# A change to a kernel

A Trainium2 kernel in raw Bass. Each change is traced through the code before it is run; then its result is given, and at the end why.

## The inputs

From the reference program:

~~~python
D_MODEL = 1024
BATCH = 1
SEQ = 512
DEPTH = 2
DEC_BATCH = 8
DEC_SEQ = 8
PAST_LEN = 4096
PAGE_SIZE = 128
H_RET = 4
DK_RET = D_MODEL // 8
DV_RET = D_MODEL // 4
D_RET_QK = H_RET * DK_RET
D_RET_V = H_RET * DV_RET
RET_CHUNK = 128
ROPE_BASE = 10000.0
D_LRU = D_MODEL
N_LRU_BLOCKS = 8
LRU_BLOCK = D_LRU // N_LRU_BLOCKS
CONV_W = 4
RG_C = 8.0
D_FF = 4 * D_MODEL
NORM_EPS = 1e-6
GN_EPS = 1e-5
D_IN = 2 * D_RET_QK + 2 * D_RET_V + 2 * D_LRU + 2 * D_MODEL
kernel_name = 'hybrid_retention_rglru_adaln_step'
_drawn_inputs = setup_inputs
def setup_inputs(seed: int = 0) -> dict:
    key = jax.random.key(seed)
    ks = jax.random.split(key, 32)
    f32 = jnp.float32
    def nrm(k, shape, scale):
        return jax.random.normal(k, shape, f32) * scale
    u = jax.random.uniform(ks[20], (DEPTH, D_LRU), f32, 0.9, 0.999)
    a0 = u ** (1.0 / RG_C)
    lru_lambda = jnp.log(a0) - jnp.log1p(-a0)
    return {
        'x_prompt': nrm(ks[0], (BATCH, SEQ, D_MODEL), 1.0),
        'x_sample': nrm(ks[1], (DEC_BATCH, DEC_SEQ, D_MODEL), 1.0),
        'c_prompt': nrm(ks[2], (BATCH, D_MODEL), 1.0),
        'c_sample': nrm(ks[3], (DEC_BATCH, D_MODEL), 1.0),
        'state_ret': nrm(ks[4], (DEPTH, DEC_BATCH, H_RET, DK_RET, DV_RET), 0.5),
        'state_lru': nrm(ks[5], (DEPTH, DEC_BATCH, D_LRU), 0.5),
        'state_conv': nrm(ks[6], (DEPTH, DEC_BATCH, CONV_W - 1, D_LRU), 1.0),
        'w_ada': nrm(ks[7], (DEPTH, D_MODEL, 6 * D_MODEL), 0.5 * D_MODEL ** -0.5),
        'b_ada': nrm(ks[8], (DEPTH, 6 * D_MODEL), 0.01),
        'norm1_g': 1.0 + nrm(ks[9], (DEPTH, D_MODEL), 0.02),
        'norm2_g': 1.0 + nrm(ks[10], (DEPTH, D_MODEL), 0.02),
        'w_in': nrm(ks[11], (DEPTH, D_MODEL, D_IN), D_MODEL ** -0.5),
        'w_proj_ret': nrm(ks[12], (DEPTH, D_RET_V, D_MODEL), D_RET_V ** -0.5),
        'w_proj_lru': nrm(ks[13], (DEPTH, D_LRU, D_MODEL), D_LRU ** -0.5),
        'w_out': nrm(ks[14], (DEPTH, D_MODEL, D_MODEL), D_MODEL ** -0.5),
        'conv_w': nrm(ks[15], (DEPTH, CONV_W, D_LRU), CONV_W ** -0.5),
        'conv_b': nrm(ks[16], (DEPTH, D_LRU), 0.01),
        'w_rg_a': nrm(ks[17], (DEPTH, N_LRU_BLOCKS, LRU_BLOCK, LRU_BLOCK), LRU_BLOCK ** -0.5),
        'b_rg_a': nrm(ks[18], (DEPTH, D_LRU), 0.01),
        'w_rg_x': nrm(ks[19], (DEPTH, N_LRU_BLOCKS, LRU_BLOCK, LRU_BLOCK), LRU_BLOCK ** -0.5),
        'b_rg_x': nrm(ks[21], (DEPTH, D_LRU), 0.01),
        'lru_lambda': lru_lambda,
        'w_mlp1': nrm(ks[22], (DEPTH, D_MODEL, D_FF), D_MODEL ** -0.5),
        'w_mlp2': nrm(ks[23], (DEPTH, D_FF, D_MODEL), D_FF ** -0.5),
        'final_g': 1.0 + nrm(ks[24], (D_MODEL,), 0.02),
    }
def setup_inputs(seed=0):
    import zlib
    import numpy as np
    out = dict(_drawn_inputs(seed))
    spreads = {}
    factors = {'norm2_g': 4.523, 'b_rg_a': 38.392, 'b_rg_x': 8.0, 'final_g': 8.224}
    for name, (base, spread) in spreads.items():
        noise = np.random.default_rng([zlib.crc32(name.encode()), seed]).standard_normal(out[name].shape)
        drawn = base * np.exp(spread * noise) if base else spread * noise
        out[name] = __import__('jax').numpy.asarray(drawn.astype(out[name].dtype))
    for name, factor in factors.items():
        out[name] = (out[name] * factor).astype(out[name].dtype)
    return out
~~~

## The kernel

This version passes the check below. Parts that the changes do not touch are left out, as marked.

~~~python
from contextlib import ExitStack
import numpy as np
import concourse.bass as bass
from concourse import mybir
F32 = mybir.dt.float32
F32R = mybir.dt.float32r
ALU = mybir.AluOpType
ACT = mybir.ActivationFunctionType
DM, SEQ, DEPTH, DB, DS, PAST = 1024, 512, 2, 8, 8, 4096
HEADS, DK, DV, CHUNK = 4, 128, 256, 128
GELU_CUBE = 0.044715
NORM_EPS, GN_EPS, DEC_W = 1e-6, 1e-5, 4
KT = DM // 128
COLS = 32
HALVES = 64
HALF_P, HALF_S = SEQ // 2, DB * DS // 2
HALF = HALF_P + HALF_S
TOK = 2 * HALF
GROUPS = 1 + DB
# ... lines 20 to 22 left out
ADA_PAIRS = ADA_GROUPS // 2
PAIR = 16
ADA_ORDER = ((0, 1), (0, 0), (0, 2), (0, 4), (0, 3), (0, 5), (1, 1), (1, 0), (1, 2), (1, 4), (1, 3), (1, 5))
ADA_JOINT = {1: 8, 2: 16, 3: 20}
# ... lines 27 to 32 stand in the diff
AT_Q, AT_K, AT_V = 0, 4, 8
AT_MA, AT_G, AT_XL, AT_GL, _, AT_MB, AT_LRU, AT_OUT = (16 + 8 * n for n in range(8))
AT_MLP = AT_OUT + 8
QUARTERS = 4
LAYER_TILES = AT_MLP + QUARTERS * 16
STREAM = DEPTH * LAYER_TILES + 4
_off = {}
_n = 0
for _name, _w in (("ident", 128), ("mean", 128), ("strips", 96), ("pick", 128), ("cos", TOK), ("sin", TOK), ("qdec", HEADS * (CHUNK + DS)), ("mask", HEADS * CHUNK),
# ... lines 42 to 50 left out
        self.eng, self.sem, self.base, self.n = eng, sem, base, 0
# ... lines 52 to 63 left out
def build(nc, stream, ada_in, x_in, c_in, small_in, fg_in, h0_in, conv_in, wrg_in, state_in, const_in,
          y_out, ret_p_out, lru_out, conv_out, ret_s_out):
    ctx = ExitStack()
    with ctx:
        at = [(nc.sbuf_base + 31) // 32 * 32]
        def place(name, shape, dt=F32, offset=None):
            size = int(np.prod(shape[1:])) * 4
            if offset is None:
                offset = at[0]
                at[0] += (size + 31) // 32 * 32
                assert at[0] <= nc.sbuf_usable_end, (name, at[0])
            t = nc.alloc_sbuf_tensor_at(name, shape, dt, offset=offset)
            offs[name] = offset
            return t
        offs = {}
        raw = place("raw", [128, 4, 1024])
        weight_h = place("weight_h", [128, 2, 1024], F32R)
        weight_l = place("weight_l", [128, 2, 1024], F32R)
# ... lines 82 to 84 left out
        b_hi = place("b_hi", [128, KT, TOK], F32R)
        b_lo = place("b_lo", [128, KT, TOK], F32R)
        mix = place("mix", [128, KT, TOK])
        qk = place("qk", [128, KT, TOK])
        o_t = place("o_t", [128, KT, TOK], F32, offs["b_hi"])
        tmp = place("tmp", [128, 8, TOK])
# ... lines 91 to 100 left out
        x_part = place("x_part", [128, 2, NB_S], F32, offs["side"] + 4096)
# ... lines 102 to 120 left out
        fg = place("fg", [128, KT])
        lru_c = place("lru_c", [128, DEPTH * KT, GROUPS])
        conv_c = place("conv_c", [128, DEPTH * KT, GROUPS, 3])
        ada = place("ada", [128, 6 * KT, GROUPS])
# ... lines 125 to 127 left out
        c_act = place("c_act", [128, KT, COLS + PAIR])
        sp_pos = place("sp_pos", [128, DEPTH * KT])
        sp_neg = place("sp_neg", [128, DEPTH * KT])
        half_ba = place("half_ba", [128, DEPTH * KT])
        half_bx = place("half_bx", [128, DEPTH * KT])
        bst = place("bst", [128, 2, 6])
        mv = place("mv", [128, 2, 2])
        gstd = place("gstd", [128, 2])
# ... lines 136 to 141 stand in the diff
        cos = cst("cos").rearrange("p (a b) -> p a b", a=2)
        sin = cst("sin").rearrange("p (a b) -> p a b", a=2)
        qdec = cst("qdec").rearrange("p (h t) -> p h t", h=HEADS)
        mask = cst("mask").rearrange("p (h t) -> p h t", h=HEADS)
        mask_s = cst("mask_s", NB_S).rearrange("p (h t) -> p h t", h=HEADS)
        kdm = cst("kdm", NB_S).rearrange("p (h t) -> p h t", h=HEADS)
        kdec, cdec, cdec_s = cst("kdec"), cst("cdec"), cst("cdec_s")
        ident, mean_w, strips, pick = cst("ident"), cst("mean"), cst("strips"), cst("pick")
        acc = [ctx.enter_context(nc.psum_tensor(f"acc{n}", [128, 2, 512], F32)) for n in range(2)]
        misc = ctx.enter_context(nc.psum_tensor("misc", [128, 4, 512], F32))
        def sem(name):
            return ctx.enter_context(nc.semaphore(name))
        raw_loaded = [sem(f"raw_loaded{n}") for n in range(4)]
        h_split, l_split, tile_done, acc_free = sem("h_split"), sem("l_split"), sem("tile_done"), sem("acc_free")
# ... lines 156 to 158 left out
        x_loaded, tables_loaded, act_squares = sem("x_loaded"), sem("tables_loaded"), sem("act_squares")
# ... lines 160 to 164 left out
        ada_turned, ada_out_ready, ada_ready, scales_ready = sem("ada_turned"), sem("ada_out_ready"), sem("ada_ready"), sem("scales_ready")
        squares_ready, square_chain, mean_ready, std_ready = sem("squares_ready"), sem("square_chain"), sem("mean_ready"), sem("std_ready")
        rstd_ready, xn_ready, h_rounded, h_ready = sem("rstd_ready"), sem("xn_ready"), sem("h_rounded"), sem("h_ready")
# ... lines 168 to 179 left out
        conv_chain, conv_kept = sem("conv_chain"), sem("conv_kept")
        wrg_loaded = [sem(f"wrg_loaded{n}") for n in range(2)]
        gates_ready, gates_read, r_ready, a_ready, e_ready, e_root = sem("gates_ready"), sem("gates_read"), sem("r_ready"), sem("a_ready"), sem("e_ready"), sem("e_root")
        lru_chain, cube_ready, gelu_tanh, gelu_ready = (
            sem("lru_chain"), sem("cube_ready"), sem("gelu_tanh"), sem("gelu_ready"))
        lru_u_ready, scans_done, y_ready, y_rounded = sem("lru_u_ready"), sem("scans_done"), sem("y_ready"), sem("y_rounded")
# ... lines 186 to 191 stand in the diff
        def carry(eng):
            eng.sem_inc(waited, 1)
        start_at_1 = {
            "dve": (x_mlp, x_mixed, qk_ready, conv_kept, lru_u_ready, scans_done, y_ready, gelu_ready, s_ready),
# ... lines 196 to 199 left out
        std, rstd = qk[:, 0, 0:HALF], qk[:, 0, HALF:TOK]
        spread_p, spread_s = misc[:, 0:2, 0:HALF_P], misc[:, 0:2, HALF_P:HALF]
        def samples(tile):
            return tile[:].rearrange("p k (a c) -> p k a c", a=2)[:, :, :, HALF_P:HALF]
        def tmp_s(n):
            return samples(tmp) if n % 2 else h_s[:].rearrange("p k (a c) -> p k a c", a=2)
        def by_sample(tile):
# ... lines 207 to 212 stand in the diff
            return row.rearrange("p (a b) -> p a b", a=2)
        def lru_rows(m):
            return [lru_t[:, q, :] for q in (m % 2, 2 + m % 2, 4 + m % 2, 6, 7)]
        block = ctx.enter_context(nc.Block())
        @block.sync
        def _(sp):
            def load(t, slot):
                sp.dma_start(raw[:, slot, :], stream[bass.ds(t, 1)].rearrange("o p n -> (o p) n")).then_inc(raw_loaded[slot], 16)
            def load_range(lay, first, count):
                with sp.Fori(0, count // 4) as i:
                    for j in range(4):
                        sp.wait_ge(l_split, lay * LAYER_TILES + i * 4 + (first + j + 1))
                        load(lay * LAYER_TILES + i * 4 + (first + j + 4), j)
            def load_ada(n, before):
                for j in range(4):
                    sp.wait_ge(ada_used, before * 4 + j + 1)
                    sp.dma_start(ada_raw[j][:], ada_in[n * 4 + j]).then_inc(ada_loaded[j], 16)
            def load_into(n, slots, loaded):
                for j in range(4):
                    sp.dma_start(slots[j][:], ada_in[n * 4 + j]).then_inc(loaded[j], 16)
            def load_step(lay, t):
                sp.wait_ge(l_split, lay * LAYER_TILES + (t + 1))
                if t >= AT_V:
                    sp.wait_ge(tile_done, lay * LAYER_TILES + (t + 1))
# ... lines 237 to 241 left out
            sp.dma_start(const[:, NFIRST:NCONST], const_in[:, NFIRST:NCONST]).then_inc(tables_loaded, 16)
            for lay in range(DEPTH):
# ... lines 244 to 255 left out
                sp.wait_ge(m_split, lay * KT + KT)
# ... lines 257 to 261 left out
                if lay == 0:
                    for qt in range(QUARTERS):
                        for t in range(16):
                            sp.wait_ge(l_split, qt * 16 + (AT_MLP + t + 1))
                            load(qt * 16 + (AT_MLP + t + 4), t % 4)
# ... lines 267 to 269 left out
                            if qt == QUARTERS - 1 and t == 10:
                                load_into(ADA_JOINT[2] + 2, first_raw[4], first_loaded[4])
                                load_into(ADA_JOINT[2] + 3, first_raw[3], first_loaded[3])
                                load_into(ADA_JOINT[2] + 1, two_raw, two_loaded)
# ... lines 274 to 282 stand in the diff
            for one_more in start_at_1["act"]:
                act.sem_inc(one_more, 1)
            act.dma_start(tmp[:, 0, 0:KT * GROUPS], c_in).then_inc(c_loaded, 16)
            act.dma_start(small[:], small_in).then_inc(small_loaded, 16)
# ... lines 287 to 292 left out
            A(c_sig, c_raw, ACT.Sigmoid).then_inc(setup_act, 1)
# ... lines 294 to 296 left out
            A(e_abs, lam, ACT.Abs).then_inc(setup_act, 1)
            act.wait_ge(setup_act, 2)
            A(e_neg, tmp[:, 3, 0:16], ACT.Exp, scale=-1.0).then_inc(setup_act, 1)
# ... lines 300 to 303 left out
            def split_h(lay, off, i, j):
                act.wait_ge(tile_done, lay * LAYER_TILES + i * 4 + (off + j + 1))
                act.wait_ge(raw_loaded[(j + 2) % 4], lay * (LAYER_TILES * 4) + i * 16 + 16 * (off // 4 + (j + 2) // 4 + 1))
                A(weight_h[:, j % 2, :], raw[:, (j + 2) % 4, :], ACT.Copy).then_inc(h_split, 1)
            def copied(lay, off, i, j):
                act.wait_ge(acc_free, lay * LAYER_TILES + i * 4 + (off + j + 3))
            def ada_row_out(p):
                act.wait_ge(ada_used, p * 8 + 8)
                A(ada_row[:], misc[:, 2 + p % 2, :], ACT.Copy).then_inc(ada_copied, 1)
            def ada_sum_out(p):
                act.wait_ge(ada_turned, p + 1)
                act.wait_ge(ada_ready, p + 2)
                pair = misc[:, 2 + p % 2, 0:384].rearrange("p (q c) -> p q c", q=4)[:, :, 0:2 * PAIR].rearrange("p q (g c) -> p g q c", g=2)
                A(ada_sum[:].rearrange("p (g q) c -> p g q c", g=2), pair[:, :, :, 0:GROUPS], ACT.Copy).then_inc(ada_out_ready, 1)
            def square_last(n):
                act.wait_ge(squares_ready, n + 1)
                A(qk[:, 1, :], x[:, KT - 1, :], ACT.Square).then_inc(act_squares, 1)
            def norm_std(n):
                act.wait_ge(mean_ready, n + 1)
                A(std, misc[:, 0, 0:HALF], ACT.Sqrt, bias=eps_n[:]).then_inc(std_ready, 1)
            def scale_tile(m, scale):
                A(prompt(one(tmp, m)), prompt(one(x, m)), ACT.Identity, scale=column(scale, m)).then_inc(scaled, 1)
            def load_root_table():
                A(gstd[:, 0:1], eps_n[:], ACT.Sqrt)
            def high(n, shift_at):
                for m in range(KT):
                    act.wait_ge(xn_ready, n * 9 + (m + 2 if n and m else m + 1))
                    A(prompt(one(h_hi, m)), prompt(one(tmp, m)), ACT.Identity, bias=column(ada, m + shift_at)).then_inc(h_rounded, 1)
                    if m == 0:
                        act.wait_ge(xn_ready, n * 9 + (2 if n else 9))
                        A(samples(h_hi), tmp_s(n), ACT.Copy).then_inc(h_rounded, 1)
            def joint(n, scale, shift_at):
# ... lines 336 to 341 left out
                act.wait_ge(ada_ready, NORM_SHIFT[n] + 2)
# ... lines 343 to 346 left out
            for lay in range(DEPTH):
# ... lines 348 to 442 left out
                for m in range(KT):
# ... lines 444 to 454 left out
                    A(taps[:, 0:TAPS], strip[:, 0:TAPS], ACT.Identity, scale=small[:, lay, S_CW + m:S_CW + m + 1],
                      bias=small[:, lay, S_CB + m:S_CB + m + 1]).then_inc(tap_ready, 1)
# ... lines 457 to 466 left out
                def decay(m):
# ... lines 468 to 472 left out
                    A(t3, t0, ACT.Exp, scale=sp_neg[:, lm:lm + 1]).then_inc(a_ready, 1)
                def gate_root(m):
                    _, t0, _, _, _ = lru_rows(m)
                    act.wait_ge(e_ready, lay * 8 + m + 1)
                    A(t0, t0, ACT.Sqrt, scale=0.25).then_inc(e_root, 1)
                def gelu_square(m):
                    g = lru_rows(m)[0]
                    a = acc[0][:, :, 0:HALF]
                    act.wait_ge(y_ready, lay * 8 + max(m - 1, 0) + 1)
                    act.wait_ge(conv_kept, lay * 8 + 8 + 1)
                    act.wait_ge(acc_free, lay * LAYER_TILES + (AT_GL + 2 * m + 2))
                    A(halves(side[:, m % 2, 0:TOK]), a, ACT.Square)
                    A(halves(g), a, ACT.Copy).then_inc(acc_free, 1)
                def gelu_root(m):
                    act.wait_ge(cube_ready, lay * 8 + m + 1)
                    A(side[:, m % 2, 0:TOK], side[:, m % 2, 0:TOK], ACT.Tanh, scale=0.7978845608028654 * GELU_CUBE).then_inc(gelu_tanh, 1)
# ... lines 489 to 500 left out
                with act.Fori(0, 2) as i:
                    for j in range(4):
                        n, m = lay * 8 + i * 4 + j, i * 4 + j
                        split_h(lay, AT_MB, i, j)
                        act.wait_ge(y_ready, lay * 8 + 8 + 1)
                        A(one(tmp, m), acc[j % 2][:, :, 0:HALF], ACT.Sigmoid).then_inc(mb_sig, 1)
                        A(one(b_hi, m), one(qk, m), ACT.Copy).then_inc(y_rounded, 1)
                for m in range(KT):
                    split_h(lay, AT_LRU, 0, m)
                    act.wait_ge(m_ready, lay * 8 + m + 1)
                    A(one(h_hi, m), one(mix, m), ACT.Copy).then_inc(m_rounded, 1)
# ... lines 512 to 520 left out
                joint(2 * lay + 1, scale2, 3 * KT)
                def ada_in_mlp(qt, t):
                    if qt == 0 and t == 2:
                        ada_sum_out(ADA_JOINT[2 * lay + 1] // 2 + 1)
                    if lay == 0 and qt % 2 and t == 3:
# ... lines 526 to 531 stand in the diff
                        ada_in_mlp(qt, m)
                        act.wait_ge(u_ready, lay * 32 + qt * 8 + m + 1)
                        A(one(b_hi, m), tmp[:, 2 + m % 2, :].rearrange("p (a b) -> p a b", a=2), ACT.Copy).then_inc(u_rounded, 1)
# ... lines 535 to 541 stand in the diff
                            if lay == 0:
                                scale_tile(m - 1, scale1)
                            else:
# ... lines 545 to 563 stand in the diff
            for j in range(4):
                act.wait_ge(raw_loaded[j], 16 * (STREAM // 4))
        @block.vector
        def _(dve):
            V = nc.vector
            dve.sem_inc(acc_free, 2)
            for one_more in start_at_1["dve"]:
# ... lines 571 to 576 stand in the diff
            c_raw, c_sig = (tmp[:, n, 0:KT * GROUPS].rearrange("p (k c) -> p k c", k=KT) for n in range(2))
            V.tensor_tensor(c_act[:, :, PAIR:PAIR + GROUPS], c_raw, c_sig, ALU.mult).then_inc(setup_dve, 1)
            V.memset(q_sm[:], 0.0)
            V.memset(p_ms[:], 0.0)
            dve.wait_ge(setup_act, 3)
            lam = small[:, :, S_LAM:S_LAM + KT]
            e, d, s, s2, p, rl = (tmp[:, 4, 16 * n:16 * n + 16] for n in range(6))
# ... lines 584 to 601 left out
            last.then_inc(squares_ready, 1)
            def first_split(t):
                dve.wait_ge(raw_loaded[t], 16)
                V.tensor_copy(weight_h[:, t, :], raw[:, t, :]).then_inc(h_split, 1)
                dve.wait_ge(h_split, t + 1)
                V.tensor_tensor(weight_l[:, t, :], raw[:, t, :], weight_h[:, t, :].bitcast(F32), ALU.subtract).then_inc(l_split, 1)
            def split_l(lay, off, i, j):
                dve.wait_ge(h_split, lay * LAYER_TILES + i * 4 + (off + j + 3))
                V.tensor_tensor(weight_l[:, j % 2, :], raw[:, (j + 2) % 4, :], weight_h[:, j % 2, :].bitcast(F32), ALU.subtract).then_inc(l_split, 1)
            def done(lay, off, i, j):
                dve.wait_ge(tile_done, lay * LAYER_TILES + i * 4 + (off + j + 1))
            def copied(lay, off, i, j):
                dve.wait_ge(acc_free, lay * LAYER_TILES + i * 4 + (off + j + 3))
            def root(n):
                dve.wait_ge(std_ready, n + 1)
                V.reciprocal(rstd, std).then_inc(rstd_ready, 1)
            def scale_samples(n, source, scale):
                V.tensor_tensor(by_sample(tmp), by_sample(source), to_samples(scale), ALU.mult).then_inc(s_scaled, 1)
            def shift_samples(n, shift_at):
                dst = tmp_s(n).rearrange("p k a (b t) -> p k a b t", t=DS)
                V.tensor_tensor(dst, by_sample(tmp), to_samples(ada[:, shift_at:shift_at + KT, :]), ALU.add).then_inc(xn_ready, 1)
            def low(n, shift_at):
                dve.wait_ge(h_rounded, n * 9 + 2)
                V.tensor_tensor(samples(h_lo), tmp_s(n), samples(h_hi).bitcast(F32), ALU.subtract).then_inc(h_ready, 1)
                for m in range(KT):
                    dve.wait_ge(h_rounded, n * 9 + (m + 2 if m else 1))
                    V.scalar_tensor_tensor(prompt(one(h_lo, m)), prompt(one(tmp, m)), column(ada, m + shift_at), prompt(one(h_hi, m)).bitcast(F32),
                                           ALU.add, ALU.subtract).then_inc(h_ready, 1)
# ... lines 630 to 647 left out
            for lay in range(DEPTH):
# ... lines 649 to 792 left out
                def scans(m):
# ... lines 794 to 800 left out
                    first = lambda b: sample(b).rearrange("p a (b t) -> p a b t", t=DS)[:, :, :, 0]
# ... lines 802 to 826 left out
                for m in range(KT):
# ... lines 828 to 832 left out
                    V.tensor_tensor(one(mix, m), acc[1][:, :, 0:HALF], one(mix, m), ALU.mult).then_inc(acc_free, 1)
# ... lines 834 to 839 left out
                with dve.Fori(0, 2) as i:
                    for j in range(4):
# ... lines 842 to 845 left out
                        V.tensor_tensor(one(b_lo, m), one(qk, m), one(b_hi, m).bitcast(F32), ALU.subtract).then_inc(acc_free, 1)
                def merge(m):
                    done(lay, AT_LRU, 0, m)
                    V.tensor_tensor(one(tmp, m), acc[m % 2][:, :, 0:HALF], one(tmp, m), ALU.mult).then_inc(acc_free, 1)
                    copied(lay, AT_LRU, 0, m)
                    V.tensor_tensor(one(mix, m), one(mix, m), one(tmp, m), ALU.add).then_inc(m_ready, 1)
                def split_merged(m):
                    dve.wait_ge(m_rounded, lay * 8 + m + 1)
                    V.tensor_tensor(one(h_lo, m), one(mix, m), one(h_hi, m).bitcast(F32), ALU.subtract).then_inc(m_split, 1)
# ... lines 855 to 860 left out
                def gated_add(j, m, gate_at, base, signal, left):
                    dve.wait_ge(signal, left + 1)
                    a = acc[j % 2][:, :, 0:HALF]
                    gate = ada[:, bass.ds(m + gate_at, 1), 0:1].rearrange("p o q -> p (o q)")
                    gs = ada[:, bass.ds(m + gate_at, 1), 1:GROUPS].rearrange("p o (a b) -> p (o a) b", a=2).unsqueeze(3).to_broadcast([128, 2, 4, DS])
                    V.scalar_tensor_tensor(prompt(one(x, m)), prompt(a), gate, prompt(one(x, m)), ALU.mult, ALU.add)
                    ts = x_part[:, j % 2, :]
                    V.tensor_tensor(ts.rearrange("p (a b t) -> p a b t", a=2, t=DS), sample(a).rearrange("p a (b t) -> p a b t", t=DS), gs, ALU.mult).then_inc(acc_free, 1)
                    base()
                    xs = sample(one(x, m))
                    V.tensor_tensor(xs, xs, ts.rearrange("p (a b) -> p a b", a=2), ALU.add).then_inc(signal, 1)
                dve.wait_ge(ada_ready, ADA_ORDER.index((lay, 4)) + 1 + 2)
# ... lines 873 to 881 left out
                for qt in range(QUARTERS):
                    with dve.Fori(0, 2) as i:
                        for j in range(4):
                            n, m = lay * 32 + qt * 8 + i * 4 + j, i * 4 + j
                            done(lay, AT_MLP, qt * 4 + i, j)
                            V.tensor_scalar(tmp[:, j % 2, :].rearrange("p (a b) -> p a b", a=2), acc[j % 2][:, :, 0:HALF], 0.0, None, ALU.max).then_inc(acc_free, 1)
                            split_l(lay, AT_MLP, qt * 4 + i, j)
                            dve.wait_ge(u_rounded, n + 1)
                            V.tensor_tensor(one(b_lo, m), tmp[:, 2 + j % 2, :].rearrange("p (a b) -> p a b", a=2), one(b_hi, m).bitcast(F32), ALU.subtract).then_inc(u_split, 1)
# ... lines 891 to 908 stand in the diff
            def sum_squares(wait, chain, between=None):
                for m in range(KT - 1):
                    if m == 5 and between is not None:
                        between()
                    wait(m)
                    if m == 0:
                        G.tensor_tensor(qk[:, 0, :], x[:, m, :], x[:, m, :], ALU.mult).then_inc(square_chain, 1)
                        continue
                    G.tensor_tensor(qk[:, 1, :], x[:, m, :], x[:, m, :], ALU.mult).then_inc(square_chain, 1)
                    pool.wait_ge(square_chain, chain + m * 2)
                    G.tensor_tensor(qk[:, 0, :], qk[:, 0, :], qk[:, 1, :], ALU.add).then_inc(square_chain, 1)
                    pool.wait_ge(square_chain, chain + m * 2 + 1)
                pool.sem_inc(squares_ready, 1)
            def add_bias(p):
                at_layer, seg = ADA_ORDER[p]
                pool.wait_ge(ada_out_ready, p + 1)
                bias = small[:, bass.ds(at_layer, 1), seg * KT:(seg + 1) * KT].rearrange("p o q -> p (o q)").unsqueeze(2).to_broadcast([128, KT, GROUPS])
                G.tensor_tensor(ada[:, seg * KT:(seg + 1) * KT, :], ada_sum[:], bias, ALU.add).then_inc(ada_ready, 1)
            pool.sem_inc(ada_ready, 2)
# ... lines 928 to 930 left out
            for lay in range(DEPTH):
# ... lines 932 to 960 left out
                def gate_head(h):
                    pool.wait_ge(s_o_t_ready, lay * 4 + h + 1 + 1)
                    for m in (2 * h, 2 * h + 1):
                        pool.wait_ge(acc_free, lay * LAYER_TILES + (AT_G + m + 3))
                        G.tensor_tensor(one(tmp, m), one(tmp, m), one(o_t, m), ALU.mult).then_inc(g_gated, 1)
# ... lines 966 to 970 left out
                pool.wait_ge(acc_free, lay * LAYER_TILES + (AT_LRU + 2))
# ... lines 972 to 974 left out
                for qt in range(QUARTERS):
                    for j in range(8):
                        pool.wait_ge(acc_free, lay * LAYER_TILES + qt * 16 + (AT_MLP + j + 3))
                        G.tensor_tensor(tmp[:, 2 + j % 2, :], tmp[:, j % 2, :], tmp[:, j % 2, :], ALU.mult).then_inc(u_ready, 1)
                        if qt == 0 and j == 2:
                            add_bias(ADA_JOINT[2 * lay + 1] // 2 + 1)
                        if lay == 0 and qt % 2 and j == 6:
                            add_bias((ADA_MLP + qt) // 2)
                    if qt == QUARTERS - 1:
# ... lines 984 to 993 stand in the diff
            for one_more in start_at_1["pe"]:
                pe.sem_inc(one_more, 1)
            def stream_tile(lay, off, i, j, rhs_hi, rhs_lo, ready=None):
                pe.wait_ge(l_split, lay * LAYER_TILES + i * 4 + (off + j + 1))
                pe.wait_ge(acc_free, lay * LAYER_TILES + i * 4 + (off + j + 1))
                for k in range(KT):
                    if ready is not None:
                        ready(k)
                    wh = weight_h[:, j % 2, k * 128:(k + 1) * 128]
                    wl = weight_l[:, j % 2, k * 128:(k + 1) * 128]
# ... lines 1004 to 1006 left out
                last.then_inc(tile_done, 1)
# ... lines 1008 to 1013 left out
            def mean_square(n):
                pe.wait_ge(squares_ready, n + 1)
                for h in range(2):
                    rows, cols = strips_of(h)
                    M(misc[rows, 0, 0:HALF], mean_w[:, 0:HALVES], qk[:, 0, cols], start=True, stop=False)
                pe.wait_ge(act_squares, KT // 2 + n)
                for h in range(2):
                    rows, cols = strips_of(h)
                    last = M(misc[rows, 0, 0:HALF], mean_w[:, 0:HALVES], qk[:, 1, cols], start=False, stop=True)
                last.then_inc(mean_ready, 1)
            def spread_root(n):
                pe.wait_ge(rstd_ready, n + 1)
                for h in range(2):
                    rows, _ = strips_of(h)
                    last = M(misc[:, h, 0:HALF], pick[rows, :], rstd[rows, :], start=True, stop=True)
                last.then_inc(spread, 1)
            def first_mean():
                pe.wait_ge(squares_ready, 1)
                pe.wait_ge(act_squares, KT // 2)
                for m in range(KT):
                    for h in range(2):
                        rows, cols = strips_of(h)
                        last = M(misc[rows, 0, 0:HALF], mean_w[:, 0:HALVES], qk[:, m, cols], start=(m == 0), stop=(m == KT - 1))
                last.then_inc(mean_ready, 1)
            def first_pair(lay, off, n):
                pe.wait_ge(l_split, lay * LAYER_TILES + off + 2)
                pe.wait_ge(acc_free, lay * LAYER_TILES + off + 2)
# ... lines 1041 to 1061 left out
            for lay in range(DEPTH):
# ... lines 1063 to 1118 left out
                def v_chunk(j, c):
                    first, last_k = j % 4 == 0, j % 4 == 3
# ... lines 1121 to 1123 left out
                    for kk in range(2):
                        k = 2 * (j % 4) + kk
                        wh, wl = (w[:, j % 2, kk * 512:(kk + 1) * 512] for w in (weight_h, weight_l))
# ... lines 1127 to 1195 left out
                def sample_updates(n, first, v_cols):
                    for q in range(2):
                        for half in range(2):
                            rows = slice(COLS * half, COLS * (half + 1))
# ... lines 1200 to 1227 left out
                def gates(m):
                    n = lay * 8 + m
                    pe.wait_ge(conv_kept, n + 1 + 1)
# ... lines 1231 to 1253 left out
                        turn((ADA_MLP + qt) // 2)
                for qt in range(QUARTERS):
                    if qt == 0:
                        first_pair(lay, AT_MLP, 2 * lay + 1)
# ... lines 1258 to 1268 stand in the diff
        a, b = _off[name]
        value = np.asarray(value, np.float32)
        t[:value.shape[0], a:b] = value.reshape(value.shape[0], -1)
    half = DK // 2
    inv = np.float32(10000.0) ** (-np.arange(half, dtype=np.float32) / np.float32(half))
    pos_p = np.arange(SEQ, dtype=np.float32).reshape(2, HALF_P)
    pos_s = np.tile(np.float32(PAST) + np.arange(DS, dtype=np.float32), DB).reshape(2, HALF_S)
# ... lines 1276 to 1286 left out
    tok = np.arange(NB_S)
    diff = tok[None, :] - tok[:, None]
    same = (tok[None, :] // DS == tok[:, None] // DS) & (diff >= 0)
    put("mask_s", np.where(same[:, None], np.exp(np.maximum(diff, 0)[:, None] * log_g[None, :, None]), 0.0))
    own = tok[:, None] // DS % (DB // 2) == np.arange(DB // 2)[None, :]
    put("kdm", own[:, None, :] * np.exp((DS - 1.0 - tok % DS)[:, None, None] * log_g[None, :, None]))
    put("kdec", np.exp((CHUNK - 1.0 - idx)[:, None] * log_g[None]))
    put("cdec", np.broadcast_to(np.exp(CHUNK * log_g), (128, HEADS)))
# ... lines 1295 to 1301 stand in the diff
    return w.reshape(KT, 128, -1, 128).transpose(2, 1, 0, 3).reshape(-1, 128, 1024)
def token_major(w):
    return w.reshape(4, 2, 128, 2, 512).transpose(3, 0, 2, 1, 4).reshape(-1, 128, 1024)
def ada_tiles(w):
    return w.reshape(4, 2, 128, ADA_GROUPS, 512).transpose(3, 0, 2, 1, 4).reshape(-1, 128, 1024)
def per_feature(a):
    a = np.moveaxis(a, -1, 0)
    return np.ascontiguousarray(np.moveaxis(a.reshape((KT, 128) + a.shape[1:]), 0, 1))
def behind_prompt(a):
    return np.ascontiguousarray(np.concatenate([np.zeros_like(a[:, :, :1]), a], axis=2))
def kernel(**inputs):
# ... lines 1313 to 1329 left out
    xs = per_feature(a["x_sample"].reshape(NB_S, DM)).reshape(128, KT, 2, HALF_S)
# ... lines 1331 to 1334 left out
    arrays = {
        "stream": stream,
        "ada_in": w_ada,
        "x_in": np.ascontiguousarray(np.concatenate([xp, xs], axis=3).reshape(128, KT, TOK)),
        "c_in": np.ascontiguousarray(per_feature(np.concatenate([a["c_prompt"], a["c_sample"]])).reshape(128, KT * GROUPS)),
        "small_in": np.ascontiguousarray(small.transpose(2, 0, 1)),
        "fg_in": np.ascontiguousarray(a["final_g"].reshape(KT, 128).T),
        "h0_in": behind_prompt(a["state_lru"].reshape(DEPTH, DB, KT, 128).transpose(3, 0, 2, 1).reshape(128, DEPTH * KT, DB)),
        "conv_in": behind_prompt(a["state_conv"].reshape(DEPTH, DB, 3, KT, 128).transpose(4, 0, 3, 1, 2).reshape(128, DEPTH * KT, DB, 3)),
        "wrg_in": np.concatenate([w_rg, w_rg[:2]]),
        "state_in": a["state_ret"],
# ... lines 1346 to 1352 stand in the diff
    ins = [nc.dram_tensor(n, v.shape, F32, kind="ExternalInput").ap() for n, v in arrays.items()]
# ... lines 1354 to 1360 stand in the diff
    return (rows(y[..., :HALF_P]).reshape(1, SEQ, DM), rows(y[..., HALF_P:]).reshape(DB, DS, DM),
            np.asarray(r["ret_p_out"]).reshape(DEPTH, 1, HEADS, DK, DV), lru[:, :1], conv[:, :1],
            np.asarray(r["ret_s_out"]), lru[:, 1:], conv[:, 1:])
~~~

## The check

Each version is built for the chip and then run in the instruction-level simulator with its race detector on. The run must end, and the outputs must be finite and agree with the reference within bounds. A version can fail by a data race, a semaphore race, a deadlock, NaN or inf, wrong values, a read of memory that it has not written, or a refusal by the build. The simulator fills memory that was never written with NaN and refuses most reads of bytes that still belong to an earlier tile.

## Change 1, to the kernel above

~~~diff
--- before.py
+++ after.py
@@ -27,6 +27,8 @@
 ADA_MLP = 12
 NORM_SHIFT = [ADA_ORDER.index(pair) + 1 for pair in ((0, 0), (0, 3), (1, 0), (1, 3))]
 NB_S = DB * DS
+STRIPS = 4
+PART = HALF // STRIPS
 PAD = DEC_W - 1
 STRIP = PAD + SEQ + DB * (PAD + DS)
 TAPS = STRIP - PAD
@@ -136,6 +138,8 @@
         grs = place("grs", [128, 2])
         eps_n = place("eps_n", [128, 1])
         eps_g = place("eps_g", [128, 1])
+        eps_q = place("eps_q", [128, 1])
+        y_half = place("y_half", [128, 2, KT, HALF], F32, offs["mix"])
         def cst(name, rows=128):
             a, b = _off[name]
             return const[0:rows, a:b]
@@ -186,6 +190,7 @@
         mb_sig, m_ready, m_rounded, m_split = sem("mb_sig"), sem("m_ready"), sem("m_rounded"), sem("m_split")
         gate_chain, x_mixed, x_mlp = sem("gate_chain"), sem("x_mixed"), sem("x_mlp")
         u_ready, u_rounded, u_split = sem("u_ready"), sem("u_rounded"), sem("u_split")
+        half_done, x_last, last_chain = sem("half_done"), sem("x_last"), sem("last_chain")
         y_done, y_rest, stored, waited = sem("y_done"), sem("y_rest"), sem("stored"), sem("waited")
         scaled, s_scaled, spread, spread_kept = sem("scaled"), sem("s_scaled"), sem("spread"), sem("spread_kept")
         c_cleared, strip_ready, hist_ready = sem("c_cleared"), sem("strip_ready"), sem("hist_ready")
@@ -207,6 +212,14 @@
             return samples(tile).rearrange("p k a (b t) -> p k a b t", t=DS)
         def to_samples(rows):
             return rows[:, :, 1:GROUPS].rearrange("p k (a b) -> p k a b", a=2).unsqueeze(4).to_broadcast([128, KT, 2, DB // 2, DS])
+        def half_cols(h):
+            return slice(h * HALF, (h + 1) * HALF)
+        def last_std(h):
+            return qk[:, 2, 2 * h * PART:(2 * h + 1) * PART]
+        def last_rstd(h):
+            return qk[:, 2, (2 * h + 1) * PART:(2 * h + 2) * PART]
+        def strips_of_half(tile):
+            return tile.rearrange("p (q c) -> p q c", q=STRIPS)
         def column(tile, m):
             return tile[:, m:m + 1, 0:1].rearrange("p o a -> p (o a)")
         def halves(row):
@@ -274,9 +287,9 @@
                                 load_ada(ADA_JOINT[2], ADA_JOINT[2] - 1)
                 else:
                     load_range(lay, AT_MLP, LAYER_TILES - AT_MLP)
-            for m in range(0, KT, 2):
-                sp.wait_ge(y_done if m < 6 else y_rest, m + 1 if m < 6 else m - 5)
-                sp.dma_start(y_out[:, m, :], tmp[:, m, :]).then_inc(stored, 16)
+            for h, m, ready, count in ((0, 0, y_done, 2), (0, 4, y_rest, 2), (0, 2, y_done, 4), (0, 6, y_rest, 4), (1, 0, y_done, 6), (1, 4, y_done, 10)):
+                sp.wait_ge(ready, count)
+                sp.dma_start(y_out[:, h, m:m + 2, :], y_half[:, h, m:m + 2, :]).then_inc(stored, 16)
         @block.scalar
         def _(act):
             A = nc.scalar.activation
@@ -526,6 +539,11 @@
                         ada_row_out((ADA_MLP + qt) // 2)
                     if lay == 0 and qt % 2 and t == 4:
                         ada_sum_out((ADA_MLP + qt) // 2)
+                if lay == DEPTH - 1:
+                    act.wait_ge(y_ready, DEPTH * 8 + 1)
+                    act.wait_ge(conv_kept, DEPTH * 8 + 1)
+                    act.dma_start(lru_out, lru_c[:]).then_inc(stored, 16)
+                    act.dma_start(conv_out, conv_c[:]).then_inc(stored, 16)
                 for qt in range(QUARTERS):
                     for m in range(8):
                         split_h(lay, AT_MLP, qt * 4, m)
@@ -535,7 +553,8 @@
                     if qt == QUARTERS - 1 and lay == 0:
                         act.wait_ge(scales_ready, 2 * lay + 3)
                     for m in range(8):
-                        split_h(lay, AT_MLP + 8, qt * 4, m)
+                        if m < 6 or qt < QUARTERS - 1 or lay == 0:
+                            split_h(lay, AT_MLP + 8, qt * 4, m)
                         ada_in_mlp(qt, 8 + m)
                         if qt == QUARTERS - 1 and m:
                             act.wait_ge(x_mlp, lay * 32 + qt * 8 + m + 1)
@@ -545,19 +564,31 @@
                                 A(tmp[:, m - 1, :], x[:, m - 1, :], ACT.Identity, scale=fg[:, m - 1:m]).then_inc(scaled, 1)
                             if m == 5:
                                 load_root_table()
-                act.wait_ge(x_mlp, lay * 32 + 32 + 1)
-            square_last(2 * DEPTH)
-            A(tmp[:, KT - 1, :], x[:, KT - 1, :], ACT.Identity, scale=fg[:, KT - 1:KT]).then_inc(scaled, 1)
-            norm_std(2 * DEPTH)
-            act.wait_ge(spread, 2 * DEPTH + 1)
-            A(qk[:, 1, :].rearrange("p (a b) -> p a b", a=2), misc[:, 0:2, 0:HALF], ACT.Copy).then_inc(spread_kept, 1)
-            act.wait_ge(y_ready, DEPTH * 8 + 1)
-            act.wait_ge(conv_kept, DEPTH * 8 + 1)
-            act.dma_start(lru_out, lru_c[:]).then_inc(stored, 16)
-            act.dma_start(conv_out, conv_c[:]).then_inc(stored, 16)
-            for m in range(1, KT, 2):
-                act.wait_ge(y_done if m < 6 else y_rest, m + 1 if m < 6 else m - 5)
-                act.dma_start(y_out[:, m, :], tmp[:, m, :]).then_inc(stored, 16)
+                if lay == 0:
+                    act.wait_ge(x_mlp, lay * 32 + 32 + 1)
+            def last_square(h):
+                act.wait_ge(x_last, h + 1)
+                act.wait_ge(squares_ready, 2 * DEPTH + 1)
+                A(qk[:, 1, half_cols(h)], x[:, KT - 1, half_cols(h)], ACT.Square).then_inc(act_squares, 1)
+            def last_scale(h):
+                A(tmp[:, KT - 1, half_cols(h)], x[:, KT - 1, half_cols(h)], ACT.Identity, scale=fg[:, KT - 1:KT]).then_inc(scaled, 1)
+            def last_root(h):
+                act.wait_ge(mean_ready, 2 * DEPTH + h + 1)
+                A(last_std(h), acc[0][:, h, 0:PART], ACT.Sqrt, bias=eps_q[:], scale=0.25).then_inc(std_ready, 1)
+            def keep_spread(h):
+                act.wait_ge(spread, 2 * DEPTH + h + 1)
+                A(strips_of_half(qk[:, 3, half_cols(h)]), misc[:, :, h * PART:(h + 1) * PART], ACT.Copy).then_inc(spread_kept, 1)
+            last_square(0)
+            last_scale(0)
+            last_root(0)
+            last_square(1)
+            keep_spread(0)
+            last_scale(1)
+            last_root(1)
+            keep_spread(1)
+            for h, m, ready, count in ((1, 2, y_done, 8), (1, 6, y_rest, 6)):
+                act.wait_ge(ready, count)
+                act.dma_start(y_out[:, h, m:m + 2, :], y_half[:, h, m:m + 2, :]).then_inc(stored, 16)
             act.wait_ge(stored, 16 * (2 + KT))
             for j in range(2):
                 act.wait_ge(wrg_loaded[j], 16 * (DEPTH * KT // 2 + 1))
@@ -571,6 +602,7 @@
                 dve.sem_inc(one_more, 1)
             V.memset(eps_n[:], NORM_EPS)
             V.memset(eps_g[:], GN_EPS)
+            V.memset(eps_q[:], NORM_EPS / 4)
             V.memset(c_act[:], 0.0).then_inc(c_cleared, 1)
             dve.wait_ge(setup_act, 1)
             dve.wait_ge(c_cleared, 1)
@@ -891,18 +923,44 @@
                     if qt == QUARTERS - 1 and lay == 0:
                         dve.wait_ge(ada_ready, ADA_ORDER.index((1, 1)) + 1 + 2)
                         gains(lay + 1, scale1, 1, S_G1)
-                    with dve.Fori(0, 2) as i:
-                        for j in range(4):
-                            done(lay, AT_MLP + 8, qt * 4 + i, j)
-                            dve.wait_ge(ada_ready, ADA_ORDER.index((lay, 5)) + 1 + 2)
-                            gated_add(j, i * 4 + j, 5 * KT, lambda: copied(lay, AT_MLP + 8, qt * 4 + i, j), x_mlp,
-                                      lay * 32 + qt * 8 + i * 4 + max(j - 1, 0))
-                            split_l(lay, AT_MLP + 8, qt * 4 + i, j)
-            root(2 * DEPTH)
-            dve.wait_ge(spread_kept, 1)
+                    dve.wait_ge(ada_ready, ADA_ORDER.index((lay, 5)) + 1 + 2)
+                    ends = lay == DEPTH - 1 and qt == QUARTERS - 1
+                    for m in range(7 if ends else 8):
+                        done(lay, AT_MLP + 8, qt * 4, m)
+                        gated_add(m % 4, m, 5 * KT, lambda: copied(lay, AT_MLP + 8, qt * 4, m), x_mlp, lay * 32 + qt * 8 + m // 4 * 4 + max(m % 4 - 1, 0))
+                        if not ends or m < 6:
+                            split_l(lay, AT_MLP + 8, qt * 4, m)
+            def last_add(h):
+                m = KT - 1
+                if h == 0:
+                    dve.wait_ge(x_mlp, DEPTH * 32 - 1 + 1)
+                    dve.wait_ge(half_done, 1)
+                else:
+                    dve.wait_ge(tile_done, DEPTH * LAYER_TILES)
+                at = half_cols(h).start
+                a, gs = acc[1][:, h, 0:HALF], ada[:, 5 * KT + m, 1 + h * DB // 2:1 + (h + 1) * DB // 2].unsqueeze(2).to_broadcast([128, DB // 2, DS])
+                ts = x_part[:, 0, h * HALF_S:(h + 1) * HALF_S]
+                V.scalar_tensor_tensor(x[:, m, at:at + HALF_P], a[:, 0:HALF_P], ada[:, 5 * KT + m, 0:1], x[:, m, at:at + HALF_P], ALU.mult, ALU.add)
+                V.tensor_tensor(ts.rearrange("p (b t) -> p b t", t=DS), a[:, HALF_P:HALF].rearrange("p (b t) -> p b t", t=DS), gs, ALU.mult).then_inc(last_chain, 1)
+                dve.wait_ge(last_chain, h + 1)
+                xs = x[:, m, at + HALF_P:at + HALF]
+                V.tensor_tensor(xs, xs, ts, ALU.add).then_inc(x_last, 1)
+            def last_reciprocal(h):
+                dve.wait_ge(std_ready, 2 * DEPTH + h + 1)
+                V.reciprocal(last_rstd(h), last_std(h)).then_inc(rstd_ready, 1)
+            def last_product(h, m):
+                dve.wait_ge(spread, 2 * DEPTH + h + 1)
+                dve.wait_ge(scaled, 2 * DEPTH * KT + (m + 1 if m < KT - 1 else KT + h))
+                V.tensor_tensor(strips_of_half(y_half[:, h, m, :]), strips_of_half(tmp[:, m, half_cols(h)]), misc[:, :, h * PART:(h + 1) * PART], ALU.mult).then_inc(y_done, 1)
+            last_add(0)
+            last_reciprocal(0)
+            last_add(1)
+            for m in range(3):
+                last_product(0, m)
+            last_reciprocal(1)
+            last_product(0, 3)
             for m in range(6):
-                dve.wait_ge(scaled, 2 * DEPTH * KT + m + 1)
-                V.tensor_tensor(halves(tmp[:, m, :]), halves(tmp[:, m, :]), misc[:, 0:2, 0:HALF], ALU.mult).then_inc(y_done, 1)
+                last_product(1, m)
         @block.gpsimd
         def _(pool):
             G = nc.gpsimd
@@ -984,10 +1042,11 @@
                         pool.wait_ge(mean_ready, lay * 2 + 2)
                         carry(pool)
                         sum_squares(lambda m: pool.wait_ge(x_mlp, lay * 32 + qt * 8 + m + 1 + 1), (2 * lay + 1) * 13)
-            pool.wait_ge(spread_kept, 1)
-            pool.wait_ge(scaled, (2 * DEPTH + 1) * KT)
-            for m in range(6, KT):
-                G.tensor_tensor(tmp[:, m, :], tmp[:, m, :], qk[:, 1, :], ALU.mult).then_inc(y_rest, 1)
+            for h, first in ((0, 4), (1, 6)):
+                pool.wait_ge(spread_kept, h + 1)
+                pool.wait_ge(scaled, 2 * DEPTH * KT + KT + h)
+                for m in range(first, KT):
+                    G.tensor_tensor(y_half[:, h, m, :], tmp[:, m, half_cols(h)], qk[:, 3, half_cols(h)], ALU.mult).then_inc(y_rest, 1)
         @block.tensor
         def _(pe):
             M = nc.tensor.matmul
@@ -1258,11 +1317,40 @@
                     for m in range(0 if qt else 2, 8):
                         stream_tile(lay, AT_MLP, qt * 4, m, h_hi, h_lo)
                         ada_in_mlp(qt, m)
-                    for m in range(8):
+                    for m in range(7 if lay == DEPTH - 1 and qt == QUARTERS - 1 else 8):
                         stream_tile(lay, AT_MLP + 8, qt * 4, m, b_hi, b_lo, b_parts(u_split, lay * 32 + qt * 8) if m in (0, 4) else None)
                         ada_in_mlp(qt, 8 + m)
-            mean_square(2 * DEPTH)
-            spread_root(2 * DEPTH)
+            def last_half(h, first, count):
+                for k in range(first, first + count):
+                    wh, wl = (w[:, 1, k * 128:(k + 1) * 128] for w in (weight_h, weight_l))
+                    for n, (w, t) in enumerate(((wh, b_hi), (wh, b_lo), (wl, b_hi))):
+                        last = M(acc[1][:, h, 0:HALF], w, t[:, k, half_cols(h)], start=(k == 0 and n == 0), stop=(k == KT - 1 and n == 2))
+                return last
+            def last_mean(h):
+                pe.wait_ge(squares_ready, 2 * DEPTH + 1)
+                pe.wait_ge(acc_free, DEPTH * LAYER_TILES + 1)
+                for row in range(2):
+                    if row:
+                        pe.wait_ge(act_squares, KT // 2 + 2 * DEPTH + h)
+                    for q in range(STRIPS):
+                        at = h * HALF + q * PART
+                        last = M(acc[0][COLS * q:COLS * (q + 1), h, 0:PART], mean_w[:, 0:COLS], qk[:, row, at:at + PART], start=(row == 0), stop=(row == 1))
+                last.then_inc(mean_ready, 1)
+            def last_spread(h):
+                pe.wait_ge(rstd_ready, 2 * DEPTH + h + 1)
+                for q in range(STRIPS):
+                    rows = slice(COLS * q, COLS * (q + 1))
+                    last = M(misc[:, q, h * PART:(h + 1) * PART], pick[rows, :], last_rstd(h)[rows, :], start=True, stop=True)
+                last.then_inc(spread, 1)
+            pe.wait_ge(l_split, DEPTH * LAYER_TILES)
+            pe.wait_ge(acc_free, DEPTH * LAYER_TILES)
+            last_half(0, 0, KT).then_inc(half_done, 1)
+            last_half(1, 0, KT // 2)
+            last_mean(0)
+            last_half(1, KT // 2, KT // 2).then_inc(tile_done, 1)
+            last_spread(0)
+            last_mean(1)
+            last_spread(1)
 def constants():
     t = np.zeros((128, NCONST), np.float32)
     def put(name, value):
@@ -1295,7 +1383,7 @@
     put("cdec_s", np.broadcast_to(np.exp(DS * log_g), (128, HEADS)))
     put("ident", np.eye(128))
     put("mean", np.full((128, 128), 1.0 / DM))
-    put("pick", np.broadcast_to(np.arange(128)[:, None] % HALVES == 0, (128, 128)))
+    put("pick", np.broadcast_to(0.5 * (np.arange(128)[:, None] % COLS == 0), (128, 128)))
     put("strips", (np.arange(128)[:, None] % COLS == np.arange(96)[None, :]) & (np.arange(96)[None, :] % PAIR < GROUPS))
     return t
 def tiles(w):
@@ -1346,7 +1434,7 @@
         "const_in": constants(),
     }
     outs = {
-        "y_out": (128, KT, TOK), "ret_p_out": (DEPTH * HEADS, DK, DV), "lru_out": (128, DEPTH * KT, GROUPS),
+        "y_out": (128, 2, KT, HALF), "ret_p_out": (DEPTH * HEADS, DK, DV), "lru_out": (128, DEPTH * KT, GROUPS),
         "conv_out": (128, DEPTH * KT, GROUPS, 3), "ret_s_out": (DEPTH, DB, HEADS, DK, DV),
     }
     nc = bacc.Bacc("TRN2", target_bir_lowering=False, num_devices=1)
@@ -1354,7 +1442,7 @@
     outs_ap = [nc.dram_tensor(n, s, F32, kind="ExternalOutput").ap() for n, s in outs.items()]
     build(nc, *ins, *outs_ap)
     r = run(nc, [arrays], core_ids=[0]).results[0]
-    y = np.asarray(r["y_out"]).reshape(128, KT, 2, HALF)
+    y = np.asarray(r["y_out"]).transpose(0, 2, 1, 3)
     rows = lambda t: t.transpose(2, 3, 1, 0).reshape(-1, DM)
     lru = np.asarray(r["lru_out"]).reshape(128, DEPTH, KT, GROUPS).transpose(1, 3, 2, 0).reshape(DEPTH, GROUPS, DM)
     conv = np.asarray(r["conv_out"]).reshape(128, DEPTH, KT, GROUPS, 3).transpose(1, 3, 4, 2, 0).reshape(DEPTH, GROUPS, 3, DM)
~~~

### Trace

1. Hunks in order.
   - `STRIPS`=4 and `PART`; HALF=256+32=288, so PART=72.
   - `eps_q` is new; `y_half` is laid over `mix`.
   - Semaphores `half_done`, `x_last`, `last_chain` are new, with helpers on qk row 2.
   - SP stores become six pair stores.
   - ACT's lru/conv stores move ahead of the MLP; its last two splits are dropped; its tail is rewritten per half.
   - DVE gets an `eps_q` memset, an unrolled gated_add loop that stops at m=6 in the last quarter, and a new tail.
   - Pool's tail is per half.
   - PE computes the last tile in halves, the means in acc[0] and the spread over four misc banks.
   - `pick` becomes 0.5 at every 32nd row; the y_out layout changes.

2. `pick` is shared with norms 0 to 3. There `pick[rows, :]` covers 64 rows, which now hold two 0.5 entries. The mean matmul uses `mean_w[:, 0:HALVES]` with all columns equal, so all 64 rows of rstd are equal and 0.5r+0.5r=r. In the tail 32 rows hold one 0.5. ACT gives sqrt(0.25·mean+eps/4), half the std; the reciprocal is 2r, times 0.5 is r. Values agree.

3. `y_half` is 2·8·288·4=18432 bytes and `mix` is 8·576·4=18432, an exact fit. The printed last reads of `mix` are ACT's `A(one(h_hi, m), one(mix, m), ...)` and DVE's split_merged, which waits `m_rounded`. DVE writes y_half behind its wait on `spread`, which PE posts after it has waited for all of `m_split`, and Pool's first write follows `spread_kept`. No overlap in time.

4. Tile counts at the end of layer 1, L=LAYER_TILES. ACT's split at m=5 prepares tile 2L-1 into slot (7)%2=1; splits for m=6 and 7 would have prepared tiles past the stream's use. DVE's split_l has the same `m < 6`. So l_split ends at 2L, which `pe.wait_ge(l_split, DEPTH * LAYER_TILES)` and SP's last load both reach. acc_free starts at 2; the last tile needs tile 2L-3 released, count 2L; `last_mean` needs m=6 released, count 2L+1, given by gated_add(6). tile_done reaches 2L from the second part of `last_half(1, ...)`.

5. Is DVE's unrolled loop the same as the Fori? `m // 4 * 4 + max(m % 4 - 1, 0)` equals i*4+max(j-1,0), and slots j%2 and (j+2)%4 are periodic in m. x_mlp starts at 1 and ends at 64. Pool's sum_squares needs at most 32+24+6+2=64, ACT at m=7 needs 64, and last_add(0) needs 64. Each is reached.

6. last_add(0): x_part[:, 0] was last read by gated_add(6), complete at x_mlp 64. It reads acc[1] bank 0 after half_done while PE writes bank 1 of acc[1], a different bank. last_add(1) waits tile_done 2L. `last_chain` gives 1 then 2, matching h+1. Operands: one PSUM tensor each, gs [128,4,8]; legal.

7. Semaphore chain for a cycle. h=0: half_done, x_last 1, squares_ready 5, act_squares 8, mean_ready 5, std_ready 5, rstd_ready 5, spread 5. h=1: tile_done 2L, x_last 2, act_squares 9, mean_ready 6, std_ready 6, rstd_ready 6, spread 6. PE's order (mean 0, half 1, spread 0, mean 1, spread 1) never waits on something later on its own queue. ACT's keep_spread(0) comes before last_root(1), and spread 5 does not depend on that. No cycle.

8. scaled: base 32, seven in the loop, then 40 and 41. DVE's waits go up to m+1, Pool's to 40+h. y_done order: h=0 gives 1 to 4, h=1 gives 5 to 10; y_rest 1 to 4 then 5 and 6. SP's and ACT's store counts match those. stored: 2+6+2=10 DMAs, and the wait is 16·10. These close.

9. last_mean writes acc[0] bank h in quadrants 32q, start on row 0, stop on row 1. ACT's last_root(0) reads bank 0 of acc[0] while PE may write bank 1 of acc[1].

10. Who touches misc banks 0 to 3 at the same time? PE's `last_spread(1)` writes `misc[:, q, 72:144]` in all four banks, gated only by `rstd_ready` 6. That comes from `last_reciprocal(1)`. DVE then issues `last_product(0, 3)`, which reads `misc[:, :, 0:72]`, the same four banks. Does anything hold PE until that read ends? The first three products stand before the reciprocal on DVE, but product (0, 3) stands after it, and PE waits on no y_done. The bytes are disjoint; the banks and quadrants are the same. The Trainium skill's PSUM page states that a TensorE write and a VectorE read in one bank × quadrant collide even at disjoint columns, with wrong read data, and that the guard must be by bank × quadrant, not by address.

11. A second pair: ACT's `keep_spread(0)` reads all four misc banks after spread 5, and DVE's last_product(0, m) reads them after the same spread 5. The removed DVE line `dve.wait_ge(spread_kept, 1)` was what kept these two apart. Now `spread_kept` is waited on by Pool alone. The same holds at h=1: keep_spread(1) against last_product(1, m), both gated only by spread 6. The PSUM page counts a ScalarE read with a VectorE read of one bank × quadrant as a collision too.

12. Could keep_spread(0) be ordered by another edge? ACT runs it after last_square(1), which needs x_last 2 from DVE's last_add(1), the instruction just before DVE's products. So both start at about the same point with no edge between them: the overlap is likely in practice, not remote. keep_spread(0) against last_spread(1) is ordered, through last_root(1) on ACT, std_ready 6 and the reciprocal.

13. Remaining places. The lru/conv stores keep their two waits, only earlier. eps_q adds 32 bytes. qk rows 2 and 3 are written by ACT before DVE, PE or Pool read them, through std_ready, rstd_ready and spread_kept. `transpose(0, 2, 1, 3)` restores the [128, KT, 2, HALF] order.

14. Weighing: arithmetic, counts and stores agree, and no deadlock appears. The fault met first is on misc: DVE reads of its banks with unordered ACT reads, then PE's last_spread(1) writing the banks that last_product(0, 3) reads. The bytes stay disjoint, so a detector working by bytes alone would let it through; a bank-aware one should report it. Forecast: a PSUM bank conflict on misc.

Verdict before the run: it fails with a data race (chance of passing: 36 in 100).

### Result

The version failed with a data race.

~~~text
PsumBankConflict: PSUM bank conflict (core 0): Activation READ(misc) and the earlier DVE READ(misc) both use PSUM bank 4, partitions 0-31, and nothing orders them: the earlier instruction is DVE instruction #1666 and engine Activation is only synchronized with DVE instructions through #1663.
Prior Instruction I-6624 : DVE TensorTensor wait:S[scaled]>=35 out=[dt.float32@y_half_128_set+576:[[4608, 128], [1, 288]]] in=[dt.float32@tmp_60_set+1152:[[4608, 128], [1, 288]], dt.float32@misc_set:[[2048, 128], [512, 4], [1, 72]]] op=AluOpType.mult  update:S[y_done]++1
Current Instruction I-2821 : ACT Activation wait:S[spread]>=5 out=[dt.float32@qk_58_set+1728:[[4608, 128], [1, 288]]] in=[dt.float32@misc_set:[[2048, 128], [512, 4], [1, 72]], 0, 1, 0] func=ActivationFunctionType.Copy  update:S[spread_kept]++1
~~~

## Trying a fix

Step 11 found this pair: the Activation instruction waiting `spread` >= 5 is `keep_spread(0)`, and DVE #1666, waiting `scaled` >= 35, is `last_product(0, 2)`. DVE needs `spread_kept` back. Step 10's conflict, `last_spread(1)` against `last_product(0, 3)`, needs the product placed before `last_reciprocal(1)`.

~~~diff
--- before.py
+++ after.py
@@ -950,5 +950,5 @@
                 V.reciprocal(last_rstd(h), last_std(h)).then_inc(rstd_ready, 1)
             def last_product(h, m):
-                dve.wait_ge(spread, 2 * DEPTH + h + 1)
+                dve.wait_ge(spread_kept, h + 1)
                 dve.wait_ge(scaled, 2 * DEPTH * KT + (m + 1 if m < KT - 1 else KT + h))
                 V.tensor_tensor(strips_of_half(y_half[:, h, m, :]), strips_of_half(tmp[:, m, half_cols(h)]), misc[:, :, h * PART:(h + 1) * PART], ALU.mult).then_inc(y_done, 1)
@@ -956,8 +956,7 @@
             last_reciprocal(0)
             last_add(1)
-            for m in range(3):
+            for m in range(4):
                 last_product(0, m)
             last_reciprocal(1)
-            last_product(0, 3)
             for m in range(6):
                 last_product(1, m)
~~~

In each half PE writes misc, ACT copies it, and only then DVE reads it. The second spread follows rstd_ready 6, now behind all four first products. ACT needs x_last 2 and rstd_ready 6 for its copies, and DVE gives both before the matching wait, so no cycle forms. The counts of y_done and spread_kept stay as they were. The remaining risk is a second fault in the rewritten tail that this conflict hid. Chance of passing: 88 in 100.

The patched version passed the check.

The run confirms that ordering DVE behind ACT's copies clears the reported fault and that no other fault shows; the patched version was not run on a chip. The patch cures the fault and gives up DVE's reads beside ACT's copy and `last_reciprocal(1)` ahead of product (0, 3). No run tested the moved product alone. "needs the product placed before `last_reciprocal(1)`" is too strong: a PE wait on `y_done` 4 before `last_spread(1)` would also order that pair. "DVE needs `spread_kept` back" is too strong as well: with all four first products ahead of the reciprocal, ACT waits on `y_done` 4 and 10 before its two copies would order those pairs the other way round.

## Why change 1 failed

The rule is the Trainium skill's PSUM page: two engines in one bank × quadrant at the same time collide, reads against reads included, so two readers of it on different engines that wait on one producer still need an order between them. Before the change, `dve.wait_ge(spread_kept, 1)` put DVE's products after ACT's copy.

A chip is harmed where the two reads overlap in time: the page measured ScalarE-read with VectorE-read raising the error on 20/20 executes, mostly with wrong data.

The trace in hindsight. Steps 11 and 12 decided it: the exact pair, the lost `spread_kept` wait and the missing edge after `last_add(1)`.

Step 14 is false in "The bytes stay disjoint": both reads of the reported pair take columns 0 to 71; of the pairs that the trace names as conflicts, only step 10's is disjoint. Step 13 is false in "qk rows 2 and 3 are written by ACT": `last_rstd`, in row 2, is written by DVE's `last_reciprocal`. Step 11's "both gated only by spread 6" leaves out DVE's wait on `scaled`, which adds no order here, since ACT posts those counts before either copy.

Step 10's pair, `last_spread(1)` against `last_product(0, 3)`, has no ordering edge in the failing version's printed lines but was not run to a report. The patched version orders it, as it orders step 11's half-1 pair. The message settles that read against read is reported. Step 3 rested on the printed reads of `mix` only.

To carry over. When code that uses PSUM is split or reordered, check for each bank × quadrant that the accesses of different engines (TensorE's writes, ScalarE's and VectorE's reads and writes) stay ordered, above all where a wait such as `spread_kept` was removed and both now wait on one producer.
